# A change to a kernel

A Trainium2 kernel in raw Bass. Each change is traced through the code before it is run; then its result is given, and at the end why.

## The inputs

From the reference program:

~~~python
D_MODEL = 1024
BATCH = 1
SEQ = 512
DEPTH = 1
HEAD_DIM = 64
MIX_WIDTH = D_MODEL
ATTN_WIDTH = MIX_WIDTH // 2
FOURIER_WIDTH = MIX_WIDTH - ATTN_WIDTH
N_FOURIER_GROUPS = FOURIER_WIDTH // HEAD_DIM
N_Q_HEADS = ATTN_WIDTH // HEAD_DIM
Q_PER_KV = 4
N_KV_HEADS = N_Q_HEADS // Q_PER_KV
KV_WIDTH = N_KV_HEADS * HEAD_DIM
IN_PROJ_WIDTH = FOURIER_WIDTH + ATTN_WIDTH + 2 * KV_WIDTH
WINDOW = 128
BLOCK = 128
N_BUCKETS = 32
MAX_DISTANCE = 128
N_EXPERTS = 16
CAPACITY_FACTOR = 2
D_EXPERT = 1024
N_ADA = 6
EPS = 1e-6
DEPTH_2 = 2
BLOCK_Q = 128
NORM_EPS = 1e-6
MLA_HEADS = 8
MLA_Q_RANK = 256
MLA_KV_RANK = 128
MLA_NOPE = 64
MLA_ROPE = 32
MLA_V = 64
ROPE_BASE = 10000.0
DIFF_HEADS = 4
DIFF_QK = 64
DIFF_V = 2 * DIFF_QK
DIL_CONFIGS = ((128, 1), (512, 4), (2048, 16))
DIL_GROUPS = len(DIL_CONFIGS)
DIL_HEADS_PER_GROUP = 4
SB_HEADS = 4
D_FF = 2816
CONV_WIDTH = 3
EVEN_IN = sum(EVEN_SPLITS)
EVEN_OUT = MLA_HEADS * MLA_V + DIFF_HEADS * DIFF_V
SB_QKV = SB_HEADS * HEAD_DIM
def setup_inputs(seed=0):
    out = dict(first_inputs(seed))
    for name, value in second_inputs(seed + 1).items():
        if name != "x":
            out[name + "_2"] = value
    return out
def setup_inputs(seed=0):
    import zlib
    import numpy as np
    out = dict(_drawn_inputs(seed))
    spreads = {}
    factors = {'norm_mix_g': 8.0,
     'norm_ffn_g': 5.161,
     'b_fourier': 2.827,
     'q_norm_g': 8.0,
     'k_norm_g': 8.0,
     'sink': 8.0,
     'ev_cq_g_2': 6.716,
     'ev_ckv_g_2': 3.635,
     'ev_lam_k2_2': 34.176,
     'ffn_conv_b_2': 16.749,
     'ev_lam_q1_2': 8.0,
     'ev_lam_k1_2': 8.0,
     'ev_lam_q2_2': 5.296,
     'ev_subln_g_2': 8.0,
     'ev_post_g_2': 6.221,
     'od_pre_g_2': 5.303,
     'od_post_g_2': 6.708,
     'ffn_pre_g_2': 3.275,
     'ffn_post_g_2': 4.685}
    for name, (base, spread) in spreads.items():
        noise = np.random.default_rng([zlib.crc32(name.encode()), seed]).standard_normal(out[name].shape)
        drawn = base * np.exp(spread * noise) if base else spread * noise
        out[name] = __import__('jax').numpy.asarray(drawn.astype(out[name].dtype))
    for name, factor in factors.items():
        out[name] = (out[name] * factor).astype(out[name].dtype)
    return out
~~~

## The kernel

This version passes the check below. Parts that the changes do not touch are left out, as marked.

~~~python
import math
from contextlib import ExitStack
import numpy as np
import concourse.bass as bass
from concourse import mybir
F32 = mybir.dt.float32
ALU = mybir.AluOpType
ACT = mybir.ActivationFunctionType
AX_X = mybir.AxisListType.X
P = 128
S = 512
TT = S // P
D = 1024
DT = D // P
HD = 64
EPS = 1e-6
NEG = -1e30
N_HEADS, KV_HEADS = 8, 2
WIN = 128
N_BUCKETS, MAX_DIST = 32, 128
BIAS_W = 512
N_EXP, CAP, D_EXP = 16, 64, 1024
PAIRS = N_EXP // 2
MLA_H, NOPE, ROPE, VD = 8, 64, 32, 64
DIFF_H, DIFF_V = 4, 128
LAM_INIT = 0.8 - 0.6 * math.exp(-0.3 * 0)
DILS = ((128, 1), (512, 4), (2048, 16))
DIL_H = 4
SB_H = 4
D_FF = 2816
FT = D_FF // P
RING = 8
SLAB = 2048
ADA_C = 6 * D // SLAB
VEC_GROUPS = [
# ... lines 36 to 43 left out
def vec_columns():
    at = {}
    for g, group in enumerate(VEC_GROUPS):
        r = 0
        for name, n, off in group:
            at.setdefault(name, g * P + r - off)
            r += n
    return at
def slopes(n):
    return [float(np.float32(2.0 ** (-8.0 * i / n))) for i in range(1, n + 1)]
# ... lines 54 to 85 left out
    norm = 1 / math.sqrt(S * HD)
# ... lines 87 to 108 left out
def build(nc, t, out, CONST_AT, stop=99):
    VEC = vec_columns()
    with ExitStack() as ctx:
        def sb(name, shape):
            return ctx.enter_context(nc.sbuf_tensor(name, shape, F32))
        sems = {}
        def sem(name):
            if name not in sems:
                sems[name] = ctx.enter_context(nc.semaphore(name))
            return sems[name]
        ring = sb("ring", [P, RING, SLAB])
        xT = sb("xT", [P, DT, S])
        hT = sb("hT", [P, DT, S])
        const = sb("const", [P, t["const"].shape[1]])
        vec = sb("vec", [P, len(VEC_GROUPS) * P])
        mod = sb("mod", [P, 48])
        gain1, gain2 = sb("gain1", [P, DT]), sb("gain2", [P, DT])
        small = sb("small", [P, 96])
        SQ = 3
        square = sb("square", [P, SQ, S])
        root = sb("root", [P, TT])
        root_diag = sb("root_diag", [P, S])
        rstd = sb("rstd", [P, 2, S])
        normed = rstd
        WORK = 20000
        work = sb("work", [P, WORK])
        bank = [ctx.enter_context(nc.psum_tensor(f"bank{i}", [P, S], F32)) for i in range(8)]
        bias_dram = nc.dram_tensor("bias_rows", (N_HEADS, BIAS_W), F32, kind="Internal").ap()
        def cst(name):
            a, w = CONST_AT[name]
            return const[:, a:a + w]
        ident, ones, head_ones = cst("ident"), cst("ones"), cst("head_ones")
        rel, causal = cst("rel"), cst("causal")
        ymix = hT
        def col(name, i=0):
            return vec[:, VEC[name] + i:VEC[name] + i + 1]
        class Area:
            def __init__(self, at=0):
                self.at = at
            def take(self, *shape):
                n = int(np.prod(shape))
                v = work[:, self.at:self.at + n]
                self.at += n
                assert self.at <= WORK, self.at
                if len(shape) == 1:
                    return v
                names = "abcd"[:len(shape)]
                return v.rearrange(f"p ({' '.join(names)}) -> p {' '.join(names)}",
                                   **{x: s for x, s in zip(names, shape)})
        eps_col = small[:, 0:1]
# ... lines 159 to 170 left out
        x_tok = a.take(TT, D)
# ... lines 172 to 175 left out
        ADA_BANK = [0, 6, 7]
# ... lines 177 to 245 left out
        out_ff = a.take(DT, S)
# ... lines 247 to 250 left out
        def slab_view(g):
            return ring[:, g % RING, :]
        def plan(pieces, used, count):
            g = len(slabs)
            slabs.append((pieces, used, count))
            slot_count[g % RING] += 16 * len(pieces)
            loaded_at[g] = slot_count[g % RING]
            return g
        def plan_cols(w, c0, n, used, count):
            kt = w.shape[0] // P
            v = slab_view(len(slabs))[:, 0:kt * n].rearrange("p (k n) -> p k n", k=kt)
            g = plan([(v, w[:, c0:c0 + n].rearrange("(k p) n -> p k n", p=P))], used, count)
            return g, v
        def plan_rows(w, k0, nk, used, count):
            n = w.shape[1]
            v = slab_view(len(slabs))[:, 0:nk * n].rearrange("p (k n) -> p k n", k=nk)
            g = plan([(v, w[k0 * P:(k0 + nk) * P, :].rearrange("(k p) n -> p k n", p=P))], used, count)
            return g, v
        def loaded(eng, g):
            eng.wait_ge(slot_loaded[g % RING], loaded_at[g])
        w_ada = t["w_ada"][0]
        ada_w = []
        def plan_ada(c):
            for k in range(DT):
                v = slab_view(len(slabs))
                ada_w.append((plan([(v, w_ada[P * k:P * k + P, SLAB * c:SLAB * c + SLAB])], sem("ada_used"), len(ada_w) + 1), v))
# ... lines 277 to 305 left out
        E_SLABS = 12
        MOE_N = N_EXP * E_SLABS
        def moe_source(e, w):
            if w < 8:
                m = t["w_gate"] if w % 2 == 0 else t["w_up"]
                k0 = w // 2
            else:
                m = t["w_down"]
                k0 = w - 8
            return m[0, e][k0 * 2 * P:(k0 + 1) * 2 * P, :].rearrange("(k p) n -> p k n", p=P)
# ... lines 316 to 327 left out
        def plan_ffn(i):
            up, down = [], []
            wu, wd = t["ffn_w_up_2"][i], t["ffn_w_down_2"][i]
            for j in range(FT):
                v = slab_view(len(slabs)).rearrange("p (k b c) -> p k b c", k=DT, b=2)
                pieces = [(v[:, :, b, :], wu[:, D_FF * b + P * j:D_FF * b + P * j + P]
                           .rearrange("(k p) n -> p k n", p=P)) for b in range(2)]
                up.append((plan(pieces, sem(f"up{i}_done"), 2 * (j + 1)), v))
            for j in range(FT // 2):
                down.append(plan_rows(wd, 2 * j, 2, sem(f"down{i}_used"), j + 1))
            return up, down
# ... lines 339 to 346 left out
        def half(v, i, n=HD):
            return v[n * (i % 2):n * (i % 2) + n]
# ... lines 349 to 387 left out
        WIN_A = ("win", win_units, HD ** -0.5, s1, [pt1[:, i, :] for i in range(2)], [[0], [1]], [[2], [3]], [4, 5])
        MLA_A = ("mla", mla_units, (NOPE + ROPE) ** -0.5, s2, [pt2[:, i, :] for i in range(2)], [[0], [1]], [[2], [3]], [4, 5])
        DIFF_A = ("diff", diff_units, 64 ** -0.5, s2_diff, [pt2[:, i, :] for i in range(2)], [[0, 1], [2, 3]], [[4], [5]], [6, 7])
        DIL_A = ("dil", dil_units, HD ** -0.5, s3, pt3, [[0, 1, 2]], [[3, 4, 5]], [6, 7])
# ... lines 392 to 395 left out
        def att_end(name, what):
            n = {a[0]: len(a[1]) for a in (WIN_A, MLA_A, DIFF_A, DIL_A)}[name]
            return sem(f"att_{what}"), FIRST_UNIT[name] + n
# ... lines 399 to 471 left out
            def seen(value):
                dve.wait_ge(sem("dve_link"), value)
# ... lines 474 to 514 left out
                        first_there = mark(dve.tensor_scalar(p0, p0, st_rec[:, v % 2, 0:1], None, ALU.mult))
                        seen(max(neg_there, first_there))
                        o = dve.scalar_tensor_tensor(p0, s[:, v % s.shape[1], S:S + w], st_rec[:, v % 2, 1:2], p0, ALU.mult, ALU.add)
                    else:
                        o = dve.tensor_scalar(p0, p0, st_rec[:, v % 2, 0:1], None, ALU.mult)
                    o.then_inc(sem("att_probs"), 1)
        NORMS = [("mix", 8, 1, 8, 0), ("qk", 5, 5, 5, 0), ("ffn", 8, 1, 8, 0), ("evpre", 8, 1, 8, 0), ("c", 3, 2, 2, 0),
                 ("sub", 4, 4, 4, 0), ("evpost", 8, 1, 0, 8), ("fpre0", 8, 1, 8, 0), ("fpost0", 8, 1, 0, 8),
                 ("odpre", 8, 1, 8, 0), ("odpost", 8, 1, 0, 8), ("fpre1", 8, 1, 8, 0), ("fpost1", 8, 1, 0, 8)]
        BEFORE = {x[0]: tuple(sum(y[c] for y in NORMS[:i]) for c in range(1, 5)) for i, x in enumerate(NORMS)}
        WIDE = [x[0] for x in NORMS if x[0] not in ("qk", "c", "sub")]
        def scaled(name, n=1):
            return sem("norm_scaled"), BEFORE[name][2] + n
        def added(name, k=DT):
            return sem("x_added"), BEFORE[name][3] + k
        def rms_act(act, name, norms):
            s0, n0, _, _ = BEFORE[name]
            i = 0
            for n, (srcs, _, inv) in enumerate(norms):
                for x in srcs:
                    if i >= SQ:
                        act.wait_ge(sem("norm_summed"), s0 + i - SQ + 1)
                    act.activation(square[:, i % SQ, :], x, ACT.Square).then_inc(sem("norm_squared"), 1)
                    i += 1
                act.wait_ge(sem("norm_summed"), s0 + i)
                if n >= 2:
                    act.wait_ge(*scaled(name, n - 1))
                act.activation(rstd[:, n % 2, :], bank[6 + n % 2][:, :], ACT.Sqrt, scale=inv, bias=eps_col)\
                   .then_inc(sem("norm_root"), 1)
        def rms_pe(pe, name, norms):
            s0, n0, _, _ = BEFORE[name]
            i = 0
            for n, (srcs, m, _) in enumerate(norms):
                if n >= 2:
                    pe.wait_ge(sem("norm_root"), n0 + n - 1)
                for j in range(len(srcs)):
                    pe.wait_ge(sem("norm_squared"), s0 + i + 1)
                    pe.matmul(bank[6 + n % 2][:, :], m, square[:, i % SQ, :], start=(j == 0), stop=(j == len(srcs) - 1))\
                      .then_inc(sem("norm_summed"), 1)
                    i += 1
        def rms_dve(dve, name, n, scale_tiles):
            n0 = BEFORE[name][1]
            dve.wait_ge(sem("norm_root"), n0 + n + 1)
            dve.reciprocal(rstd[:, n % 2, :], rstd[:, n % 2, :]).then_inc(sem("norm_inverse"), 1)
            dve.wait_ge(sem("norm_inverse"), n0 + n + 1)
            for o, x, g in scale_tiles:
                e = dve.scalar_tensor_tensor(o, x, g, rstd[:, n % 2, :], ALU.mult, ALU.mult)
            e.then_inc(sem("norm_scaled"), 1)
        def wide_square(act, name, k, x):
            s0 = BEFORE[name][0]
            if k >= SQ:
                act.wait_ge(sem("norm_summed"), s0 + k - SQ + 1)
            act.activation(square[:, k % SQ, :], x, ACT.Square).then_inc(sem("norm_squared"), 1)
        def wide_root(act, name):
            s0, n0, _, _ = BEFORE[name]
            act.wait_ge(sem("norm_summed"), s0 + DT)
            act.activation(root[:, :], bank[6][:, 0:TT], ACT.Sqrt, scale=1.0 / D, bias=eps_col)\
               .then_inc(sem("norm_root"), 1)
        def wide_sum(pe, name, k):
            s0 = BEFORE[name][0]
            pe.wait_ge(sem("norm_squared"), s0 + k + 1)
            for i in range(TT):
                mm = pe.matmul(bank[6][:, i:i + 1], square[:, k % SQ, P * i:P * i + P], ones[:, 0:1],
                               start=(k == 0 and i == 0), stop=(k == DT - 1), skip_group_check=True)
            mm.then_inc(sem("norm_summed"), 1)
        def wide_spread(pe, name):
            n = WIDE.index(name)
            pe.wait_ge(sem("norm_diag"), n + 1)
            pe.matmul(bank[7][:, :], ones, root_diag[:, :], start=True, stop=True).then_inc(sem("norm_spread"), 1)
        def wide_diag(dve, name):
            n, n0 = WIDE.index(name), BEFORE[name][1]
            dve.wait_ge(sem("norm_root"), n0 + 1)
            dve.reciprocal(root[:, :], root[:, :]).then_inc(sem("norm_inverse"), 1)
            dve.wait_ge(sem("norm_inverse"), n0 + 1)
            for i in range(TT):
                e = dve.tensor_scalar(root_diag[:, P * i:P * i + P], ident, root[:, i:i + 1], None, ALU.mult)
            e.then_inc(sem("norm_diag"), 1)
            dve.wait_ge(sem("norm_spread"), n + 1)
        def wide_scale(dve, name, gain):
            wide_diag(dve, name)
            for k in range(DT):
                dve.scalar_tensor_tensor(hT[:, k, :], xT[:, k, :], gain(k), bank[7][:, :], ALU.mult, ALU.mult)\
                   .then_inc(sem("norm_scaled"), 1)
        def add_normed_dve(dve, name, src, gain):
            wide_diag(dve, name)
            t0 = BEFORE[name][3]
            for k in range(DT):
                if k >= 2:
                    dve.wait_ge(*added(name, k - 1))
                dve.scalar_tensor_tensor(normed[:, k % 2, :], src[:, k, :], gain(k), bank[7][:, :], ALU.mult, ALU.mult)\
                   .then_inc(sem("norm_tile"), 1)
                dve.wait_ge(sem("norm_tile"), t0 + k + 1)
                dve.tensor_tensor(xT[:, k, :], xT[:, k, :], normed[:, k % 2, :], ALU.add).then_inc(sem("x_added"), 1)
        def norm_x_act(act, name, ready):
            for k in range(DT):
                act.wait_ge(*ready(k))
                wide_square(act, name, k, xT[:, k, :])
            wide_root(act, name)
        def norm_x_pe(pe, name):
            for k in range(DT):
                wide_sum(pe, name, k)
            wide_spread(pe, name)
        def out_norm_act(act, step, name, o):
            for k in range(DT):
                copy_out(act, step, k, 4, o[:, k, :], P, S)
                act.wait_ge(sem(f"{step}_copied"), k + 1)
                wide_square(act, name, k, o[:, k, :])
            wide_root(act, name)
        q1_tiles = [q1[:, i, :] for i in range(4)]
        NORM_QK = [([x], head_ones, 1.0 / HD) for x in q1_tiles + [k1]]
        NORM_C = [([cq[:, 0, :], cq[:, 1, :]], ones, 1.0 / 256), ([ckv], ones, 1.0 / 128)]
        NORM_SUB = [([ymix[:, 4 + h, :]], ones, 1.0 / DIFF_V) for h in range(DIFF_H)]
        def project_pe(pe, name, banks, tiles, ready=None, norm=None):
            for i, (g, st, mv, m, w) in enumerate(tiles):
                loaded(pe, g)
                if i >= len(banks):
                    pe.wait_ge(sem(f"{name}_copied"), i - len(banks) + 1)
                for kt in range(len(st)):
                    if ready and i == 0:
                        pe.wait_ge(*ready(kt))
                    mm = pe.matmul(bank[banks[i % len(banks)]][0:m, 0:w], st[kt], mv[kt], start=(kt == 0),
                                   stop=(kt == len(st) - 1))
                mm.then_inc(sem(f"{name}_done"), 1)
                if norm and i >= 1:
                    wide_sum(pe, norm, i - 1)
            if norm:
                wide_sum(pe, norm, len(tiles) - 1)
                wide_spread(pe, norm)
        def features(gv, src, c0, n=P):
            g, v = gv
            kt = v.shape[1]
            return (g, [v[:, k, c0:c0 + n] for k in range(kt)], [src[:, k, :] for k in range(kt)], n, S)
        def tokens(gv, src, i, c0, n):
            g, v = gv
            kt = v.shape[1]
            return (g, [src[:, k, P * i:P * i + P] for k in range(kt)], [v[:, k, c0:c0 + n] for k in range(kt)], P, n)
        def copy_out(eng, name, i, nb, o, m, w, scale=1.0):
            eng.wait_ge(sem(f"{name}_done"), i + 1)
            src = bank[i % nb][0:m, 0:w]
            eng.activation(o, src, ACT.Copy, scale=scale).then_inc(sem(f"{name}_copied"), 1)
        in1_tiles = ([tokens(in_u[j], hT, i, 0, 256) for j in range(2) for i in range(TT)]
                     + [(g, [v[:, k, r, :] for k in range(DT)], [hT[:, k, :] for k in range(DT)], P, S)
# ... lines 657 to 674 left out
        SB_COL = [0, 512, 896, 1152]
        def sb_part(v, kt):
            return v[:, SB_COL[kt]:SB_COL[kt] + S - P * kt]
        block = ctx.enter_context(nc.Block())
        def sb_scores_pe(pe, h):
            if h:
                pe.wait_ge(sem("sb_keep"), h)
            for kt in range(TT):
                w = S - P * kt
                pe.matmul(bank[kt][:, 0:w], half(sk3, h)[:, h // 2, P * kt:P * kt + P],
                          half(sq3, h)[:, h // 2, P * kt:S], start=True, stop=True).then_inc(sem("sb_scores"), 1)
        def sb_after_pe(pe, h):
            pe.wait_ge(sem("sb_keep"), h + 1)
            for kt in reversed(range(TT)):
                if kt == 0 and h:
                    pe.wait_ge(sem("sb_out"), h)
                w = S - P * kt
                lk = sb_lk[h % 2]
                mm = pe.matmul(bank[4 + kt][:, 0:w], cst("later_keys"), sb_part(lk, kt), start=True, stop=(kt == TT - 1))
                for k2 in range(kt + 1, TT):
                    mm = pe.matmul(bank[4 + kt][:, P * (k2 - kt):w], ones, sb_part(lk, k2), start=False, stop=(k2 == TT - 1))
                mm.then_inc(sem("sb_after"), 1)
        def sb_values_pe(pe, h):
            pe.wait_ge(sem("sb_weights"), h + 1)
            for kt in range(TT):
                mm = pe.matmul(bank[4][0:HD, P * kt:S], sv3[:, kt, HD * h:HD * h + HD], sb_part(sb_a[h % 2], kt),
                               start=(kt == 0), stop=(kt == TT - 1))
            mm.then_inc(sem("sb_pv"), 1)
        def sb_log_act(act, h):
            t = sb_t[h % 2]
            if h >= 2:
                act.wait_ge(sem("sb_keep"), h - 1)
            for kt in range(TT):
                act.wait_ge(sem("sb_scores"), TT * h + kt + 1)
                act.activation(sb_part(t, kt), bank[kt][:, 0:S - P * kt], ACT.Abs).then_inc(sem("sb_abs"), 1)
            act.wait_ge(sem("sb_abs"), TT * h + TT)
            act.activation(t, t, ACT.Exp, scale=-1.0).then_inc(sem("sb_small"), 1)
            act.wait_ge(sem("sb_small"), h + 1)
            act.activation(t, t, ACT.Ln, bias=1.0).then_inc(sem("sb_log"), 1)
        def sb_exp_act(act, h):
            act.wait_ge(sem("sb_sum"), h + 1)
            act.activation(sb_a[h % 2], sb_a[h % 2], ACT.Exp).then_inc(sem("sb_exp"), 1)
        def sb_out_act(act, h):
            act.wait_ge(sem("sb_pv"), h + 1)
            act.activation(half(ymix, h)[:, 2 + h // 2, :], bank[4][0:HD, :], ACT.Copy).then_inc(sem("sb_out"), 1)
# ... lines 720 to 734 left out
        def sb_sum_dve(dve, h):
            if h >= 2:
                dve.wait_ge(sem("sb_pv"), h - 1)
            for kt in reversed(range(TT)):
                dve.wait_ge(sem("sb_after"), TT * h + TT - kt)
                o = dve.tensor_tensor(sb_part(sb_a[h % 2], kt), bank[4 + kt][:, 0:S - P * kt], sb_part(sb_lb[h % 2], kt), ALU.add)
            o.then_inc(sem("sb_sum"), 1)
        def sb_weights_dve(dve, h):
            dve.wait_ge(sem("sb_exp"), h + 1)
            for kt in range(TT):
                d = sb_part(sb_a[h % 2], kt)[:, 0:P]
                o = dve.tensor_tensor(d, d, cst("strict"), ALU.mult)
            o.then_inc(sem("sb_weights"), 1)
        @block.sync
        def _(sp):
            sp.dma_start(x_tok, t["x"][0].rearrange("(i p) d -> p i d", p=P)).then_inc(sem("x_loaded"), 16)
            sp.dma_start(const[:, :], t["const"]).then_inc(sem("const_loaded"), 16)
            def load(g):
                pieces, _, _ = slabs[g]
                if g >= RING:
                    _, used, count = slabs[g - RING]
                    sp.wait_ge(used, count)
                for o, i in pieces:
                    sp.dma_start(o, i).then_inc(slot_loaded[g % RING], 16)
            sp.wait_ge(sem("vec_loaded"), 16 * sum(len(g) for g in VEC_GROUPS))
            for g in range(RING):
                load(g)
            for g in range(RING, MOE_0):
                load(g)
            if stop >= 6:
                def moe_load(e, w, m):
                    slot = (MOE_0 + m) % RING
                    sp.dma_start(ring[:, slot, :].rearrange("p (k n) -> p k n", k=2), moe_source(e, w))\
                      .then_inc(slot_loaded[slot], 16)
                for m in range(RING):
                    _, used, count = slabs[MOE_0 - RING + m]
                    sp.wait_ge(used, count)
                    moe_load(0, m, m)
                with sp.Fori(0, PAIRS - 1) as i:
                    for s in range(2 * E_SLABS):
                        sp.wait_ge(sem("moe_used"), i * (2 * E_SLABS) + (s + 1))
                        moe_load(i * 2 + (RING + s) // E_SLABS, (RING + s) % E_SLABS, RING + s)
                for s in range(2 * E_SLABS - RING):
                    m = MOE_N - 2 * E_SLABS + RING + s
                    sp.wait_ge(sem("moe_used"), m - RING + 1)
                    moe_load(m // E_SLABS, m % E_SLABS, m)
            if stop >= 7:
                for g in range(MOE_0 + MOE_N, len(slabs)):
                    if stop < 8 and g > ev_out[-1][0]: break
                    if stop < 9 and g > ffn_w[0][1][-1][0]: break
                    if stop < 10 and g > od_out[-1][0]: break
                    load(g)
            sp.wait_ge(sem("y_copied"), 2 * TT)
            sp.dma_start(out[0].rearrange("(i p) d -> p i d", p=P), x_tok).then_inc(sem("y_stored"), 16)
            sp.wait_ge(sem("y_stored"), 16)
        @block.gpsimd
        def _(pool):
            for o, name in ((qg_col, "q_norm_g"), (kg_col, "k_norm_g")):
                for b in range(2):
                    pool.dma_start(o[HD * b:HD * b + HD], t[name].rearrange("a n -> n a")).then_inc(sem("gain_loaded"), 16)
            pool.dma_start(subln_g, t["ev_subln_g_2"].rearrange("a n -> n a")).then_inc(sem("gain_loaded"), 16)
            pool.dma_start(sink_b, t["sink"].to_broadcast([P, N_HEADS])).then_inc(sem("gain_loaded"), 16)
            for i, name in enumerate(("ev_lam_q1_2", "ev_lam_k1_2", "ev_lam_q2_2", "ev_lam_k2_2")):
                pool.dma_start(lam_b[:, i, :], t[name].to_broadcast([P, HD])).then_inc(sem("lam_loaded"), 16)
            if stop >= 2:
                pool.wait_ge(sem("x_turned"), DT)
                pool.wait_ge(sem("lam_used"), 1)
                pool.wait_ge(sem("vec_turned"), len(VEC_GROUPS))
                pool.memset(chan_w, 0.0).then_inc(sem("chan_zero"), 1)
                pool.wait_ge(sem("chan_zero"), 1)
                pool.memset(relb[N_BUCKETS:N_BUCKETS + 1], 1.0).then_inc(sem("mask_row"), 1)
                pool.dma_start(wf[0:HD].rearrange("c (g d) -> c g d", g=8), t["w_fourier"][0].rearrange("g c d -> c g d"))\
                    .then_inc(sem("wf_loaded"), 16)
                pool.dma_start(relb[0:N_BUCKETS], t["rel_bias"]).then_inc(sem("relb_loaded"), 16)
                pool.wait_ge(sem("four_done"), TT)
                pool.wait_ge(sem("mask_row"), 1)
                pool.memset(mod_row[:, 1:ADA_C, :], 0.0).then_inc(sem("rest_zero"), 1)
            if stop >= 5:
                pool.wait_ge(sem("out1_done"), DT)
                pool.dma_start(w_rt, t["w_router"][0].rearrange("(k p) e -> p k e", p=P)).then_inc(sem("router_loaded"), 16)
        @block.tensor
        def _(pe):
            pe.wait_ge(sem("const_loaded"), 16)
            pe.wait_ge(sem("vec_loaded"), 16 * sum(len(g) for g in VEC_GROUPS))
            for g, group in enumerate(VEC_GROUPS):
                n = sum(x[1] for x in group)
                if g >= 2:
                    pe.wait_ge(sem("vec_copied"), g - 1)
                pe.transpose(bank[g % 2][:, 0:n], vec_row[0:n, g, :], ident[0:n, 0:n]).then_inc(sem("vec_turned"), 1)
            pe.wait_ge(sem("x_loaded"), 16)
            for k in range(DT):
# ... lines 826 to 833 left out
            def ada_slab(m):
                loaded(pe, ada_w[m][0])
                s = m % DT
                for j in range(TT):
                    mm = pe.matmul(bank[ADA_BANK[m // DT]][32 * j:32 * j + 1, :], silu_c[:, s:s + 1],
                                   ada_w[m][1][:, S * j:S * j + S], start=(s == 0), stop=(s == DT - 1))
                mm.then_inc(sem("ada_used"), 1)
            def ada_turn(c):
                pe.wait_ge(sem("ada_row"), c + 1)
                for q in range(TT):
                    mm = pe.transpose(bank[ADA_BANK[c]][:, P * q:P * q + 97], mod_row[0:97, c, P * q:P * q + P],
                                      ident[0:97, 0:97])
                mm.then_inc(sem("ada_turned"), 1)
            for m in range(DT):
                ada_slab(m)
            ada_turn(0)
            wide_spread(pe, "mix")
            project_pe(pe, "in1", [0, 1, 2, 3], in1_tiles, ready=lambda k: (sem("h1_ready"), k + 1))
            if stop >= 2:
                rms_pe(pe, "qk", NORM_QK)
                pe.wait_ge(sem("wf_loaded"), 16)
                pe.wait_ge(sem("in1_copied"), len(in1_tiles))
                cd = cst("chan_dft")
# ... lines 857 to 926 left out
                def moe_loaded(i, m):
                    slot = (MOE_0 + m) % RING
                    pe.wait_ge(slot_loaded[slot], i * (16 * 2 * E_SLABS // RING) + (moe_base[slot] + 16 * (m // RING + 1)))
                    return ring[:, slot, :].rearrange("p (k n) -> p k n", k=2)
# ... lines 931 to 970 left out
                            pe.wait_ge(sem("scattered"), i * DT + (k - 1))
                        pe.matmul(bank[(7, 2)[k % 2]][:, :], y_e[:, P * k:P * k + P], g_T, start=True, stop=True)\
                          .then_inc(sem("scatter_done"), 1)
                    pe.wait_ge(sem("scattered"), i * DT + DT)
# ... lines 975 to 1010 left out
            def ffn_pe(i):
                norm_x_pe(pe, f"fpre{i}")
                up, down = ffn_w[i]
                for j, (g, v) in enumerate(up):
                    loaded(pe, g)
                    for b in range(2):
                        if j >= 3:
                            pe.wait_ge(sem(f"up{i}_conv"), 2 * (j - 3) + b + 1)
                        for k in range(DT):
                            if j == 0 and b == 0:
                                pe.wait_ge(*scaled(f"fpre{i}", k + 1))
                            mm = pe.matmul(bank[2 * (j % 3) + b][:, :], v[:, k, b, :], hT[:, k, :], start=(k == 0), stop=(k == DT - 1))
                        mm.then_inc(sem(f"up{i}_done"), 1)
                pe.wait_ge(sem(f"up{i}_conv"), 2 * FT)
                for j, (g, v) in enumerate(down):
                    loaded(pe, g)
                    pe.wait_ge(sem(f"up{i}_act"), 2 * j + 2)
                    for k2 in range(2):
                        k = 2 * j + k2
                        for m in range(DT):
                            mm = pe.matmul(bank[m][:, :], v[:, k2, P * m:P * m + P], ff[:, k, :], start=(k == 0), stop=(k == FT - 1))
                    mm.then_inc(sem(f"down{i}_used"), 1)
                pe.wait_ge(sem(f"down{i}_copied"), DT)
                norm_x_pe(pe, f"fpost{i}")
            if stop >= 8:
                ffn_pe(0)
            if stop >= 9:
                norm_x_pe(pe, "odpre")
                project_pe(pe, "odin", [0, 1, 2, 3], odin_tiles, ready=lambda k: scaled("odpre", k + 1))
# ... lines 1040 to 1052 left out
                pe.wait_ge(sem("sb_out"), SB_H)
                project_pe(pe, "out3", [0, 1, 2, 3],
                           [features(gv, ymix, P * c) for gv in od_out for c in range(4)],
                           norm="odpost")
            if stop >= 10:
                ffn_pe(1)
            pe.wait_ge(sem("x_final"), 1)
            for i in range(TT):
                for j in range(2):
                    n = 2 * i + j
                    if n >= 4:
                        pe.wait_ge(sem("y_copied"), n - 3)
                    for k in range(4):
                        mm = pe.transpose(bank[n % 4][:, P * k:P * k + P], xT[:, 4 * j + k, P * i:P * i + P], ident)
                    mm.then_inc(sem("y_turned"), 1)
        @block.scalar
        def _(act):
            flat = {n: t[n] for n in VEC}
            for g, group in enumerate(VEC_GROUPS):
                r = 0
                for name, n, off in group:
# ... lines 1074 to 1078 left out
            for g, group in enumerate(VEC_GROUPS):
                n = sum(x[1] for x in group)
                act.wait_ge(sem("vec_turned"), g + 1)
                act.activation(vec[:, P * g:P * g + n], bank[g % 2][:, 0:n], ACT.Copy).then_inc(sem("vec_copied"), 1)
            act.wait_ge(sem("vec_copied"), len(VEC_GROUPS))
            act.activation(silu_c, vec[:, VEC["c"]:VEC["c"] + DT], ACT.Silu).then_inc(sem("silu_c"), 1)
            for k in range(DT):
                act.wait_ge(sem("x_turned"), k + 1)
                act.activation(xT[:, k, :], bank[2 + k % 4][:, :], ACT.Copy).then_inc(sem("x_copied"), 1)
            act.wait_ge(sem("lam_dots"), 1)
            act.activation(lam_t[:, 2:4], lam_t[:, 0:2], ACT.Exp).then_inc(sem("lam_exp"), 1)
            act.wait_ge(sem("eps_set"), 1)
            norm_x_act(act, "mix", lambda k: (sem("x_copied"), k + 1))
            def ada_rows(c):
                act.wait_ge(sem("rest_zero" if c else "rows_zero"), 1)
                act.wait_ge(sem("ada_used"), DT * (c + 1))
                for j in range(TT):
                    r = act.activation(mod_row[32 * j:32 * j + 1, c, :], bank[ADA_BANK[c]][32 * j:32 * j + 1, :], ACT.Copy)
                r.then_inc(sem("ada_row"), 1)
# ... lines 1098 to 1167 left out
            if stop >= 7:
# ... lines 1169 to 1173 left out
                for h in range(MLA_H):
                    act.wait_ge(sem("mlaq_done"), 2 * h + 1)
                    act.activation(q_mla[0:96, h, :], bank[h % 2][0:96, :], ACT.Copy).then_inc(sem("mlaq_copied"), 1)
                for h in range(MLA_H):
                    act.wait_ge(sem("mlak_done"), h + 1)
                    act.activation(k_mla[0:NOPE, h, :], bank[h % 4][0:NOPE, :], ACT.Copy).then_inc(sem("mlak_copied"), 1)
                for i in range(TT):
                    act.wait_ge(sem("mlak_done"), MLA_H + i + 1)
                    act.activation(v_mla[:, i, :], bank[(MLA_H + i) % 4][:, :], ACT.Copy).then_inc(sem("mlak_copied"), 1)
                attention_act(act, MLA_A)
                attention_act(act, DIFF_A)
# ... lines 1185 to 1187 left out
            def ffn_act(i):
                norm_x_act(act, f"fpre{i}", lambda k: added(("evpost", "odpost")[i], k + 1))
                cb, cw = VEC["ffn_conv_b_2"] + 44 * i, VEC["ffn_conv_w_2"] + 132 * i
                for j in range(FT):
                    for b in range(2):
                        f = FT * b + j
                        n = 2 * j + b
                        act.wait_ge(sem(f"up{i}_done"), n + 1)
                        if j >= 2:
                            act.wait_ge(sem(f"up{i}_act"), j - 1)
                        act.activation(conv[:, j % 2, b, :], bank[2 * (j % 3) + b][:, :], ACT.Identity,
                                       scale=vec[:, cw + 88 + f:cw + 89 + f], bias=vec[:, cb + f:cb + f + 1])\
                           .then_inc(sem(f"up{i}_tap"), 1)
                    act.wait_ge(sem(f"up{i}_conv"), 2 * j + 1)
                    act.activation(conv[:, j % 2, 0, :], conv[:, j % 2, 0, :], ACT.Silu).then_inc(sem(f"up{i}_silu"), 1)
                for m in range(DT):
                    act.wait_ge(sem(f"down{i}_used"), FT // 2)
                    act.activation(out_ff[:, m, :], bank[m][:, :], ACT.Copy).then_inc(sem(f"down{i}_copied"), 1)
                for m in range(DT):
                    act.wait_ge(sem(f"down{i}_copied"), m + 1)
                    wide_square(act, f"fpost{i}", m, out_ff[:, m, :])
                wide_root(act, f"fpost{i}")
            if stop >= 8:
                ffn_act(0)
            if stop >= 9:
                norm_x_act(act, "odpre", lambda k: added("fpost0", k + 1))
                sq_at = len(odin_out) - TT - 4
# ... lines 1215 to 1223 left out
                    if h + 2 < SB_H:
                        sb_log_act(act, h + 2)
                    sb_out_act(act, h)
                out_norm_act(act, "out3", "odpost", out_odd)
            if stop >= 10:
                ffn_act(1)
            for n in range(2 * TT):
                act.wait_ge(sem("y_turned"), n + 1)
                act.activation(x_tok[:, n // 2, S * (n % 2):S * (n % 2) + S], bank[n % 4][:, :], ACT.Copy)\
                   .then_inc(sem("y_copied"), 1)
        @block.vector
        def _(dve):
            links = [0]
            def mark(ins):
                links[0] += 1
                ins.then_inc(sem("dve_link"), 1)
                return links[0]
            def link(ins):
                dve.wait_ge(sem("dve_link"), mark(ins))
            dve.memset(eps_col, EPS).then_inc(sem("eps_set"), 1)
            dve.memset(mod_row[:, 0, :], 0.0).then_inc(sem("rows_zero"), 1)
            dve.wait_ge(sem("lam_loaded"), 64)
# ... lines 1246 to 1248 left out
            link(dve.tensor_tensor(lam_t[:, 4:5], lam_t[:, 3:4], lam_t[:, 2:3], ALU.subtract))
            dve.tensor_scalar(neg_lam, lam_t[:, 4:5], -LAM_INIT, None, ALU.add).then_inc(sem("lam_used"), 1)
            dve.wait_ge(sem("gain_loaded"), 96)
            link(dve.tensor_scalar(subln_g, subln_g, 1.0 - LAM_INIT, None, ALU.mult))
            mod_v = mod[:, :].rearrange("p (c j q) -> p c j q", c=ADA_C, j=TT)
            b_v = vec[:, VEC["b_ada"]:VEC["b_ada"] + 48].rearrange("p (c j q) -> p c j q", c=ADA_C, j=TT)
            def ada_columns(c):
                dve.wait_ge(sem("ada_turned"), c + 1)
                turned = bank[ADA_BANK[c]][:, :].rearrange("p (q j r) -> p j q r", q=TT, j=TT)[:, :, :, 0]
                link(dve.tensor_tensor(mod_v[:, c], turned, b_v[:, c], ALU.add))
            def ada_gain(o, scale, g):
                link(dve.scalar_tensor_tensor(o[:, :], mod[:, scale:scale + DT], 1.0, vec[:, VEC[g]:VEC[g] + DT], ALU.add, ALU.mult))
            ada_columns(0)
# ... lines 1262 to 1275 left out
                                             ALU.add).then_inc(sem("out1_copied"), 1)
# ... lines 1277 to 1321 left out
                                                 ALU.mult, ALU.add).then_inc(sem("scattered"), 1)
                    dve.wait_ge(sem("scattered"), i * DT + DT)
            if stop >= 7:
# ... lines 1325 to 1327 left out
                R = slice(NOPE, NOPE + ROPE)
# ... lines 1329 to 1342 left out
                def diff_bias(u):
                    if u % TT == 0:
                        link(dve.scalar_tensor_tensor(dbias, rel, slopes(DIFF_H)[u // TT], causal, ALU.mult, ALU.add))
# ... lines 1346 to 1353 left out
            def ffn_dve(i):
                wide_scale(dve, f"fpre{i}", lambda k: col("ffn_pre_g_2", DT * i + k))
                cw = VEC["ffn_conv_w_2"] + 132 * i
                for j in range(FT):
                    for b in range(2):
                        f = FT * b + j
                        n = 2 * j + b
                        y, u = conv[:, j % 2, b, :], bank[2 * (j % 3) + b]
                        dve.wait_ge(sem(f"up{i}_tap"), n + 1)
                        link(dve.scalar_tensor_tensor(y[:, 1:S], u[:, 0:S - 1], vec[:, cw + 44 + f:cw + 45 + f], y[:, 1:S],
                                                      ALU.mult, ALU.add))
                        dve.scalar_tensor_tensor(y[:, 2:S], u[:, 0:S - 2], vec[:, cw + f:cw + f + 1], y[:, 2:S],
                                                 ALU.mult, ALU.add).then_inc(sem(f"up{i}_conv"), 1)
                    dve.wait_ge(sem(f"up{i}_silu"), j + 1)
                    dve.wait_ge(sem(f"up{i}_conv"), 2 * j + 2)
                    dve.tensor_tensor(ff[:, j, :], conv[:, j % 2, 0, :], conv[:, j % 2, 1, :], ALU.mult)\
                       .then_inc(sem(f"up{i}_act"), 1)
                add_normed_dve(dve, f"fpost{i}", out_ff, lambda k: col("ffn_post_g_2", DT * i + k))
            if stop >= 8:
                dve.wait_ge(*added("evpost"))
                ffn_dve(0)
            if stop >= 9:
                dve.wait_ge(*added("fpost0"))
                wide_scale(dve, "odpre", lambda k: col("od_pre_g_2", k))
                dsl = slopes(3 * DIL_H)
                def dil_bias(u):
                    if u % TT == 0:
                        h = u // TT
                        for g in range(3):
                            hd = g * DIL_H + h
                            link(dve.scalar_tensor_tensor(bias3[:, g, :], rel, dsl[hd], cst(f"dil{g}"), ALU.mult, ALU.add))
# ... lines 1385 to 1391 left out
                    if h + 2 < SB_H:
                        sb_keep_dve(dve, link, h + 2)
                add_normed_dve(dve, "odpost", out_odd, lambda k: col("od_post_g_2", k))
            if stop >= 10:
                dve.wait_ge(*added("odpost"))
                ffn_dve(1)
            dve.wait_ge(*{99: added("fpost1"), 9: added("odpost"), 8: added("fpost0"), 7: added("evpost"),
                          6: (sem("scattered"), DT * PAIRS), 4: (sem("out1_copied"), DT)}[stop])
            dve.memset(small[:, 95:96], 0.0).then_inc(sem("x_final"), 1)
_INS = ["x", "c", "rel_bias", "w_ada", "b_ada", "norm_mix_g", "norm_ffn_g", "w_in", "w_fourier", "b_fourier", "q_norm_g",
        "k_norm_g", "sink", "w_out", "w_router", "w_gate", "w_up", "w_down", "ev_pre_g_2", "ev_w_in_2", "ev_cq_g_2",
        "ev_w_uq_2", "ev_ckv_g_2", "ev_w_ukv_2", "ev_lam_q1_2", "ev_lam_k1_2", "ev_lam_q2_2", "ev_lam_k2_2",
        "ev_subln_g_2", "ev_w_out_2", "ev_post_g_2", "od_pre_g_2", "od_w_in_2", "od_w_out_2", "od_post_g_2",
        "ffn_pre_g_2", "ffn_w_up_2", "ffn_conv_w_2", "ffn_conv_b_2", "ffn_w_down_2", "ffn_post_g_2"]
def kernel(**inputs):
# ... lines 1407 to 1412 left out
    t = {n: nc.dram_tensor(f"in_{n}", a.shape, mybir.dt.from_np(a.dtype), kind="ExternalInput").ap()
         for n, a in arrays.items()}
    out = nc.dram_tensor("out", (1, S, D), F32, kind="ExternalOutput").ap()
# ... lines 1416 to 1419 left out
~~~

## The check

Each version is built for the chip and then run in the instruction-level simulator with its race detector on. The run must end, and the outputs must be finite and agree with the reference within bounds. A version can fail by a data race, a semaphore race, a deadlock, NaN or inf, wrong values, a read of memory that it has not written, or a refusal by the build. The simulator fills memory that was never written with NaN and refuses most reads of bytes that still belong to an earlier tile.

## Change 1, to the kernel above

~~~diff
--- before.py
+++ after.py
@@ -126,8 +126,7 @@
         small = sb("small", [P, 96])
         SQ = 3
         square = sb("square", [P, SQ, S])
-        root = sb("root", [P, TT])
-        root_diag = sb("root_diag", [P, S])
+        root = sb("root", [P, S])
         rstd = sb("rstd", [P, 2, S])
         normed = rstd
         WORK = 20000
@@ -518,6 +517,7 @@
                     else:
                         o = dve.tensor_scalar(p0, p0, st_rec[:, v % 2, 0:1], None, ALU.mult)
                     o.then_inc(sem("att_probs"), 1)
+        DOWN_ORDER = [6, 0, 1, 2, 3, 4, 5, 7]
         NORMS = [("mix", 8, 1, 8, 0), ("qk", 5, 5, 5, 0), ("ffn", 8, 1, 8, 0), ("evpre", 8, 1, 8, 0), ("c", 3, 2, 2, 0),
                  ("sub", 4, 4, 4, 0), ("evpost", 8, 1, 0, 8), ("fpre0", 8, 1, 8, 0), ("fpost0", 8, 1, 0, 8),
                  ("odpre", 8, 1, 8, 0), ("odpost", 8, 1, 0, 8), ("fpre1", 8, 1, 8, 0), ("fpost1", 8, 1, 0, 8)]
@@ -568,43 +568,36 @@
         def wide_root(act, name):
             s0, n0, _, _ = BEFORE[name]
             act.wait_ge(sem("norm_summed"), s0 + DT)
-            act.activation(root[:, :], bank[6][:, 0:TT], ACT.Sqrt, scale=1.0 / D, bias=eps_col)\
+            act.activation(root[:, :], bank[6][:, :], ACT.Sqrt, scale=1.0 / D, bias=eps_col)\
                .then_inc(sem("norm_root"), 1)
         def wide_sum(pe, name, k):
             s0 = BEFORE[name][0]
             pe.wait_ge(sem("norm_squared"), s0 + k + 1)
-            for i in range(TT):
-                mm = pe.matmul(bank[6][:, i:i + 1], square[:, k % SQ, P * i:P * i + P], ones[:, 0:1],
-                               start=(k == 0 and i == 0), stop=(k == DT - 1), skip_group_check=True)
-            mm.then_inc(sem("norm_summed"), 1)
-        def wide_spread(pe, name):
-            n = WIDE.index(name)
-            pe.wait_ge(sem("norm_diag"), n + 1)
-            pe.matmul(bank[7][:, :], ones, root_diag[:, :], start=True, stop=True).then_inc(sem("norm_spread"), 1)
-        def wide_diag(dve, name):
-            n, n0 = WIDE.index(name), BEFORE[name][1]
+            pe.matmul(bank[6][:, :], ones, square[:, k % SQ, :], start=(k == 0), stop=(k == DT - 1))\
+              .then_inc(sem("norm_summed"), 1)
+        def wide_inverse(dve, name):
+            n0 = BEFORE[name][1]
             dve.wait_ge(sem("norm_root"), n0 + 1)
             dve.reciprocal(root[:, :], root[:, :]).then_inc(sem("norm_inverse"), 1)
             dve.wait_ge(sem("norm_inverse"), n0 + 1)
-            for i in range(TT):
-                e = dve.tensor_scalar(root_diag[:, P * i:P * i + P], ident, root[:, i:i + 1], None, ALU.mult)
-            e.then_inc(sem("norm_diag"), 1)
-            dve.wait_ge(sem("norm_spread"), n + 1)
         def wide_scale(dve, name, gain):
-            wide_diag(dve, name)
+            wide_inverse(dve, name)
             for k in range(DT):
-                dve.scalar_tensor_tensor(hT[:, k, :], xT[:, k, :], gain(k), bank[7][:, :], ALU.mult, ALU.mult)\
+                dve.scalar_tensor_tensor(hT[:, k, :], xT[:, k, :], gain(k), root[:, :], ALU.mult, ALU.mult)\
                    .then_inc(sem("norm_scaled"), 1)
         def add_normed_dve(dve, name, src, gain):
-            wide_diag(dve, name)
+            wide_inverse(dve, name)
             t0 = BEFORE[name][3]
-            for k in range(DT):
-                if k >= 2:
-                    dve.wait_ge(*added(name, k - 1))
-                dve.scalar_tensor_tensor(normed[:, k % 2, :], src[:, k, :], gain(k), bank[7][:, :], ALU.mult, ALU.mult)\
-                   .then_inc(sem("norm_tile"), 1)
-                dve.wait_ge(sem("norm_tile"), t0 + k + 1)
-                dve.tensor_tensor(xT[:, k, :], xT[:, k, :], normed[:, k % 2, :], ALU.add).then_inc(sem("x_added"), 1)
+            for k in range(DT + 1):
+                if k < DT:
+                    if k >= 2:
+                        dve.wait_ge(*added(name, k - 1))
+                    dve.scalar_tensor_tensor(normed[:, k % 2, :], src[:, k, :], gain(k), root[:, :], ALU.mult, ALU.mult)\
+                       .then_inc(sem("norm_tile"), 1)
+                if k >= 1:
+                    dve.wait_ge(sem("norm_tile"), t0 + k)
+                    dve.tensor_tensor(xT[:, k - 1, :], xT[:, k - 1, :], normed[:, (k - 1) % 2, :], ALU.add)\
+                       .then_inc(sem("x_added"), 1)
         def norm_x_act(act, name, ready):
             for k in range(DT):
                 act.wait_ge(*ready(k))
@@ -613,7 +606,6 @@
         def norm_x_pe(pe, name):
             for k in range(DT):
                 wide_sum(pe, name, k)
-            wide_spread(pe, name)
         def out_norm_act(act, step, name, o):
             for k in range(DT):
                 copy_out(act, step, k, 4, o[:, k, :], P, S)
@@ -639,7 +631,6 @@
                     wide_sum(pe, norm, i - 1)
             if norm:
                 wide_sum(pe, norm, len(tiles) - 1)
-                wide_spread(pe, norm)
         def features(gv, src, c0, n=P):
             g, v = gv
             kt = v.shape[1]
@@ -784,9 +775,11 @@
                     if stop < 9 and g > ffn_w[0][1][-1][0]: break
                     if stop < 10 and g > od_out[-1][0]: break
                     load(g)
-            sp.wait_ge(sem("y_copied"), 2 * TT)
-            sp.dma_start(out[0].rearrange("(i p) d -> p i d", p=P), x_tok).then_inc(sem("y_stored"), 16)
-            sp.wait_ge(sem("y_stored"), 16)
+            for j in range(2):
+                sp.wait_ge(sem("y_copied"), 4 * (j + 1))
+                sp.dma_start(out[0][:, S * j:S * j + S].rearrange("(i p) d -> p i d", p=P), x_tok[:, :, S * j:S * j + S])\
+                  .then_inc(sem("y_stored"), 16)
+            sp.wait_ge(sem("y_stored"), 32)
         @block.gpsimd
         def _(pool):
             for o, name in ((qg_col, "q_norm_g"), (kg_col, "k_norm_g")):
@@ -847,7 +840,6 @@
             for m in range(DT):
                 ada_slab(m)
             ada_turn(0)
-            wide_spread(pe, "mix")
             project_pe(pe, "in1", [0, 1, 2, 3], in1_tiles, ready=lambda k: (sem("h1_ready"), k + 1))
             if stop >= 2:
                 rms_pe(pe, "qk", NORM_QK)
@@ -1030,7 +1022,7 @@
                         for m in range(DT):
                             mm = pe.matmul(bank[m][:, :], v[:, k2, P * m:P * m + P], ff[:, k, :], start=(k == 0), stop=(k == FT - 1))
                     mm.then_inc(sem(f"down{i}_used"), 1)
-                pe.wait_ge(sem(f"down{i}_copied"), DT)
+                pe.wait_ge(sem(f"down{i}_copied"), 1)
                 norm_x_pe(pe, f"fpost{i}")
             if stop >= 8:
                 ffn_pe(0)
@@ -1056,15 +1048,13 @@
                            norm="odpost")
             if stop >= 10:
                 ffn_pe(1)
-            pe.wait_ge(sem("x_final"), 1)
-            for i in range(TT):
-                for j in range(2):
-                    n = 2 * i + j
-                    if n >= 4:
-                        pe.wait_ge(sem("y_copied"), n - 3)
-                    for k in range(4):
-                        mm = pe.transpose(bank[n % 4][:, P * k:P * k + P], xT[:, 4 * j + k, P * i:P * i + P], ident)
-                    mm.then_inc(sem("y_turned"), 1)
+            for k in range(DT):
+                pe.wait_ge(*added("fpost1", k + 1))
+                if k >= 4:
+                    pe.wait_ge(sem("y_copied"), k - 3)
+                for i in range(TT):
+                    mm = pe.transpose(bank[k % 4][:, P * i:P * i + P], xT[:, k, P * i:P * i + P], ident)
+                mm.then_inc(sem("y_turned"), 1)
         @block.scalar
         def _(act):
             flat = {n: t[n] for n in VEC}
@@ -1200,12 +1190,9 @@
                            .then_inc(sem(f"up{i}_tap"), 1)
                     act.wait_ge(sem(f"up{i}_conv"), 2 * j + 1)
                     act.activation(conv[:, j % 2, 0, :], conv[:, j % 2, 0, :], ACT.Silu).then_inc(sem(f"up{i}_silu"), 1)
-                for m in range(DT):
-                    act.wait_ge(sem(f"down{i}_used"), FT // 2)
-                    act.activation(out_ff[:, m, :], bank[m][:, :], ACT.Copy).then_inc(sem(f"down{i}_copied"), 1)
-                for m in range(DT):
-                    act.wait_ge(sem(f"down{i}_copied"), m + 1)
-                    wide_square(act, f"fpost{i}", m, out_ff[:, m, :])
+                act.wait_ge(sem(f"down{i}_used"), FT // 2)
+                for n, m in enumerate(DOWN_ORDER):
+                    wide_square(act, f"fpost{i}", n, bank[m][:, :])
                 wide_root(act, f"fpost{i}")
             if stop >= 8:
                 ffn_act(0)
@@ -1227,9 +1214,9 @@
                 out_norm_act(act, "out3", "odpost", out_odd)
             if stop >= 10:
                 ffn_act(1)
-            for n in range(2 * TT):
-                act.wait_ge(sem("y_turned"), n + 1)
-                act.activation(x_tok[:, n // 2, S * (n % 2):S * (n % 2) + S], bank[n % 4][:, :], ACT.Copy)\
+            for k in range(DT):
+                act.wait_ge(sem("y_turned"), k + 1)
+                act.activation(x_tok[:, :, P * k:P * k + P], bank[k % 4][:, :].rearrange("p (i d) -> p i d", i=TT), ACT.Copy)\
                    .then_inc(sem("y_copied"), 1)
         @block.vector
         def _(dve):
@@ -1368,6 +1355,10 @@
                     dve.wait_ge(sem(f"up{i}_conv"), 2 * j + 2)
                     dve.tensor_tensor(ff[:, j, :], conv[:, j % 2, 0, :], conv[:, j % 2, 1, :], ALU.mult)\
                        .then_inc(sem(f"up{i}_act"), 1)
+                for n, m in enumerate(DOWN_ORDER):
+                    dve.wait_ge(sem("norm_squared"), BEFORE[f"fpost{i}"][0] + n + 1)
+                    dve.tensor_scalar(out_ff[:, m, :], bank[m][:, :], 1.0, None, ALU.mult).then_inc(sem(f"down{i}_copied"), 1)
+                dve.wait_ge(sem(f"down{i}_copied"), DT)
                 add_normed_dve(dve, f"fpost{i}", out_ff, lambda k: col("ffn_post_g_2", DT * i + k))
             if stop >= 8:
                 dve.wait_ge(*added("evpost"))
@@ -1395,9 +1386,6 @@
             if stop >= 10:
                 dve.wait_ge(*added("odpost"))
                 ffn_dve(1)
-            dve.wait_ge(*{99: added("fpost1"), 9: added("odpost"), 8: added("fpost0"), 7: added("evpost"),
-                          6: (sem("scattered"), DT * PAIRS), 4: (sem("out1_copied"), DT)}[stop])
-            dve.memset(small[:, 95:96], 0.0).then_inc(sem("x_final"), 1)
 _INS = ["x", "c", "rel_bias", "w_ada", "b_ada", "norm_mix_g", "norm_ffn_g", "w_in", "w_fourier", "b_fourier", "q_norm_g",
         "k_norm_g", "sink", "w_out", "w_router", "w_gate", "w_up", "w_down", "ev_pre_g_2", "ev_w_in_2", "ev_cq_g_2",
         "ev_w_uq_2", "ev_ckv_g_2", "ev_w_ukv_2", "ev_lam_q1_2", "ev_lam_k1_2", "ev_lam_q2_2", "ev_lam_k2_2",
~~~

### Trace

1. Hunks, in order.
- `root` grows to [P, S]; `root_diag` is removed.
- New `DOWN_ORDER = [6, 0, 1, 2, 3, 4, 5, 7]`.
- `wide_root` reads all of `bank[6]`; `wide_sum` becomes one matmul, `ones` times `square[:, k % SQ, :]`, into `bank[6]`; `wide_spread` and `wide_diag` go, with `norm_diag`, `norm_spread` and `bank[7]`; `wide_inverse` is new; `wide_scale` and `add_normed_dve` read `root`; the add loop is skewed by one trip.
- `wide_spread` calls leave `norm_x_pe`, `project_pe` and the "mix" place.
- The store splits into two DMAs on `y_stored`.
- `ffn_pe` waits `down{i}_copied` 1 instead of 8.
- Final transposes go per feature tile on `x_added`; `x_final` goes.
- `ffn_act` squares straight from `bank[m]`; the final copy is re-indexed.
- `ffn_dve` copies `bank[m]` into `out_ff`.

2. Does any caller of a removed name remain? `WIDE` stays defined. The "mix" call of `wide_spread` is removed in the diff. The vector code after `ada_columns(0)` (old lines 1262 to 1275) is left out and no hunk touches it; whether it goes through `wide_scale` or names `wide_diag` and `bank[7]` directly is not printed, so this stays open. Space: `root` gains 2032 bytes and `root_diag` frees 2048, a net loss of 16 bytes.

3. Values of the new sum. The matmul gives `ones.T @ square`: every partition holds the per-token sum over 128 features, 512 fp32 columns, exactly one bank. `start=(k == 0)` opens the group and k = 1..7 accumulate. `wide_root` waits `norm_summed` s0 + 8, attached to the eighth matmul, and writes sqrt(sum/1024 + eps) into all of `root`. This equals what `bank[7]` held after the old spread, once inverted. `wide_inverse` waits on `norm_inverse` after the reciprocal, so the same-engine read is ordered.

4. Is `root` overwritten while VectorE still reads it? It is now read by the scaling instructions of each wide norm. For "evpost" then "fpre0": reads are the `scalar_tensor_tensor` at k = 0..7; the add of tile 7 waits `norm_tile` t0 + 8; `norm_x_act` of "fpre0" waits `added("evpost", 8)` before its last square, and `wide_root` follows through `norm_summed`. The same chain covers "fpost0" to "odpre" and "odpost" to "fpre1". For "fpre" to "fpost": `ffn_pe` waits `scaled(fpre, k + 1)` up to 8 before the up matmuls, and `ffn_act` waits `down{i}_used` 11. For "odpre": `ready=scaled("odpre", k + 1)`. The hand-overs around "mix", "ffn" and "evpre" are in lines left out. The printed ones are closed.

5. Skewed loop of `add_normed_dve`. k = 0 writes `normed[0]` (`norm_tile` t0 + 1). k = 1 writes `normed[1]`, waits t0 + 1, adds tile 0 from `normed[0]` (`x_added` t0 + 1). k = 2 waits `added(name, 1)`, the add that read `normed[0]`, then rewrites it. k = 7 waits added 6, the add of tile 5 from `normed[1]`, issued at k = 6. k = 8 waits t0 + 8 and adds tile 7. Eight increments of each semaphore, matching column 4 of `NORMS`. Every wait names an earlier instruction, so no stall. All SBUF inputs start at partition 0.

6. End of the FFN, ScalarE against VectorE on a bank. ScalarE waits `down{i}_used` 11 (FT // 2); the Trainium skill's "TensorE: Matmul & The Clock Gate" states that matmuls complete in program order, so all eight banks are final. Square n reads `bank[DOWN_ORDER[n]]`; the vector copy n waits `norm_squared` s0 + n + 1 before reading the same bank. ScalarE has moved to another bank by then, so the read-against-read collision does not arise.

7. TensorE reusing `bank[6]`. `DOWN_ORDER[0]` is 6: square 0 reads it, copy 0 follows and brings `down{i}_copied` to 1, and TensorE waits for that before `wide_sum` k = 0 overwrites the bank. Later copies read banks 0 to 5 and 7, never 6. Deadlock test: square 3 waits `norm_summed` s0 + 1, which needs matmul 0, which needs copy 0 and square 0; neither depends on square 3. Copy 7 needs square 7, which needs `norm_summed` s0 + 5, reachable. `down{i}_copied` has one incrementer, the in-order vector queue, and ends at 8; `dve.wait_ge(..., DT)` orders the writes of `out_ff` before `add_normed_dve` reads them.

8. Does `out_ff` overlap something live? It was written by ScalarE after `down{i}_used` 11; the vector copies inherit that wait through `norm_squared`, so the write starts no earlier than before.

9. Removing the wait for 8 copies: who next writes the banks? After "fpost0", `norm_x_pe("odpre")` writes `bank[6]` after a square that waits `added("fpost0", 1)`, which follows `wide_inverse`, `wide_root` and all eight copies. "odin" on banks 0 to 3 comes later still. After "fpost1", transpose k = 0 waits `added("fpost1", 1)`, behind the same chain.

10. `bank[6]` against other users, now written in all 512 columns. `ADA_BANK` uses 6 and 7 for c = 1, 2; those calls are left out. The old sum already wrote that bank, with `skip_group_check=True`, and was read by `wide_root`. One order is lost: TensorE used to wait `norm_diag`, hence `norm_root`, before going on. For "mix", `h1_ready` gates "in1" and `rms_pe("qk")` follows. For "fpre{i}", bank 6 is next written by the down matmuls, after `scaled`. For "evpost" and "odpost", the next writer is `wide_sum` of "fpre", gated by `added`. For "odpre", `scaled` gates "odin". In "out3", the first sum into bank 6 follows `sb_out` 4, downstream of `sb_sum_dve`'s read of banks 4 to 7.

11. Output path. Transpose (k, i) puts tokens 128i.. on partitions, features 128k.. at columns 128i of `bank[k % 4]`. The copy views the bank as [P, 4, 128] and writes `x_tok[:, :, 128k:128k + 128]`: token 128i + p, correct. k = 4 waits `y_copied` 1 for bank 0; k = 7 waits 4 for bank 3. Store j = 0 waits 4 copies, columns 0 to 511; j = 1 waits 8, columns 512 to 1023. Copies 4 to 7 write columns the first store does not read. The only wait on `y_stored` is the full 32, so two DMAs sharing it is sound. `x_tok` lies in `work`; each copy follows `added("fpost1", k + 1)`, not all eight adds as `x_final` gave. If `x_tok` overlaps `out_ff`, copy 0 could overwrite tiles still unread by trips k up to 7; the offsets are in lines left out, so this is unresolved. The `conv` and `ff` reads have all ended by then.

12. The removed table had no key 10; with `stop=99` `added("fpost1")` is produced, so the waits in step 11 are met.

13. Weighing. No printed line shows a fault. The riskiest new access is the overwrite of `bank[6]` by `wide_sum`, closed by `pe.wait_ge(sem(f"down{i}_copied"), 1)` with 6 first in `DOWN_ORDER`. Open points rest on unseen lines: the early write of `x_tok` against `out_ff`, and the "mix" vector code. On the printed lines the version is expected to pass; a data race is the likeliest alternative.

Verdict before the run: it passes the check (chance of passing: 62 in 100).

### Result

The version passed the check.

## Why change 1 passed

A near version failed with a data race:

~~~text
PsumBankConflict: PSUM bank conflict (core 0): Activation READ(bank6) and the earlier DVE READ(bank6) both use PSUM bank 6, partitions 0-31, and nothing orders them: the earlier instruction is DVE instruction #858 and engine Activation is only synchronized with DVE instructions through #857.
[cut]
~~~

From that version to this one:

~~~diff
--- before.py
+++ after.py
@@ -1356,6 +1356,6 @@
                     dve.tensor_tensor(ff[:, j, :], conv[:, j % 2, 0, :], conv[:, j % 2, 1, :], ALU.mult)\
                        .then_inc(sem(f"up{i}_act"), 1)
-                dve.wait_ge(sem(f"down{i}_used"), FT // 2)
-                for m in DOWN_ORDER:
+                for n, m in enumerate(DOWN_ORDER):
+                    dve.wait_ge(sem("norm_squared"), BEFORE[f"fpost{i}"][0] + n + 1)
                     dve.tensor_scalar(out_ff[:, m, :], bank[m][:, :], 1.0, None, ALU.mult).then_inc(sem(f"down{i}_copied"), 1)
                 dve.wait_ge(sem(f"down{i}_copied"), DT)
~~~

The change most easily breaks at the end of the FFN, where two engines read the down-projection banks. In the earlier kernel ScalarE alone copied `bank[m]` into `out_ff` and squared the SBUF copy. Now `wide_square(act, f"fpost{i}", n, bank[m][:, :])` reads each bank on ScalarE and the `tensor_scalar` into `out_ff[:, m, :]` reads it on VectorE, both in `DOWN_ORDER`.

The rule comes from the Trainium skill's "PSUM — Partial Sum Buffer": two engines on one bank and quadrant at once collide, a read against a read included, and readers mostly get wrong data. The line that keeps it is `dve.wait_ge(sem("norm_squared"), BEFORE[f"fpost{i}"][0] + n + 1)`: copy n starts after square n has completed on the same bank, while later squares read other banks.

The near version had `dve.wait_ge(sem(f"down{i}_used"), FT // 2)` there, the same count 11 that releases ScalarE, so both engines opened on bank 6 unordered. The message reports an Activation read and an earlier DVE read of bank 6 with nothing between them; in the lines that differ the pair is square 0 and copy 0, since the later read of bank 6 by `wide_root` follows copy 0 through `down{i}_copied` 1 and `norm_summed`.

TensorE's reuse of bank 6 in `wide_sum` is held by `pe.wait_ge(sem(f"down{i}_copied"), 1)` with 6 first in `DOWN_ORDER`. Behaviour on a chip: not run.

The trace in hindsight. Step 6 decided it: it named the read-against-read collision and the `norm_squared` wait whose absence failed the near version. Step 7 closed the overwrite of bank 6. Step 13 ranked the overwrite as the riskiest access; the near run points at the reads of step 6. Steps 2, 4, 10 and 11 rested partly on left-out lines. The pass settles them for the simulator: no removed name is still called in the "mix" vector code, the unseen hand-overs of `root` and bank 6 are ordered, and the earlier write of `x_tok` meets no unread tile of `out_ff`.

To carry over. When a change makes ScalarE and VectorE both read the same PSUM bank and quadrant, check, bank by bank, that one engine's read is ordered after the completion of the other's (here by the wait on `norm_squared`, and through TensorE for `wide_root`); a shared wait on the matmul's semaphore orders neither reader against the other.
